# A change to a kernel

A Trainium2 kernel in raw Bass. Each change is traced through the code before it is run; then its result is given, and at the end why.

## The inputs

From the reference program:

~~~python
D_MODEL = 1024
BATCH = 1
SEQ = 256
DEPTH = 2
N_EVEN = (DEPTH + 1) // 2
N_ODD = DEPTH // 2
NORM_EPS = 1e-6
HEAD_DIM = 64
ROPE_DIM = HEAD_DIM // 4
ROPE_THETA = 500000.0
MASK_NEG = -1e30
RWKV_HEADS = 8
RWKV_WIDTH = RWKV_HEADS * HEAD_DIM
RWKV_DECAY_RANK = 32
RWKV_A_RANK = 32
RWKV_GATE_RANK = 96
RWKV_GN_EPS = 64e-5
RWKV_COLS = 3 * RWKV_WIDTH + RWKV_DECAY_RANK + RWKV_A_RANK + RWKV_GATE_RANK
RWKV_SPLITS = [RWKV_WIDTH, 2 * RWKV_WIDTH, 3 * RWKV_WIDTH, 3 * RWKV_WIDTH + RWKV_DECAY_RANK, 3 * RWKV_WIDTH + RWKV_DECAY_RANK + RWKV_A_RANK]
NSA_Q_HEADS = 8
NSA_KV_HEADS = 2
NSA_GROUP = NSA_Q_HEADS // NSA_KV_HEADS
NSA_WIDTH = NSA_Q_HEADS * HEAD_DIM
NSA_KV_WIDTH = NSA_KV_HEADS * HEAD_DIM
NSA_COLS = NSA_WIDTH + 6 * NSA_KV_WIDTH + 3 * NSA_Q_HEADS
NSA_SPLITS = [NSA_WIDTH + i * NSA_KV_WIDTH for i in range(7)]
CMP_BLOCK = 32
CMP_STRIDE = 16
CMP_HIDDEN = 2 * HEAD_DIM
SLC_BLOCK = 64
SLC_TOPN = 16
SLC_Q_CHUNK = 64
WINDOW = 512
WIN_BLOCK = 128
~~~

## The kernel

This version passes the check below. Parts that the changes do not touch are left out, as marked.

~~~python
import math
import numpy as np
import concourse.bass as bass
from concourse import mybir
from contextlib import ExitStack
F32 = mybir.dt.float32
F32R = mybir.dt.float32r
U32 = mybir.dt.uint32
I32 = mybir.dt.int32
ALU = mybir.AluOpType
ACT = mybir.ActivationFunctionType
AX = mybir.AxisListType
P = 128
D = 1024
SEQ = 256
HALVES = SEQ // P
KD = D // P
BANK = 512
# ... lines 19 to 32 left out
MH = 32
# ... lines 34 to 36 left out
SSM_COLS = DI + XBC + MH
NXT = XBC // P
EXPERTS, EG, EPG, FH = 32, 4, 8, 512
CAP, CAP_S = 64, 32
# ... lines 41 to 47 stand in the diff
OVER_RING = 2
FIRST_KEY = 16384.0
def columns(spec):
    at, out = 0, {}
    for name, n in spec:
        out[name] = (at, n)
        at += n
    return out, at
CHK = 64
# ... lines 57 to 67 stand in the diff
                       ("rb0", 1), ("rb1", 1)])
ROWS, NROWS = columns([("mix0", D), ("ffn0", D), ("mix1", D), ("ffn1", D), ("final", D), ("gn_w", RW),
                       ("gn_b", RW), ("dt_bias", MH), ("a_log", MH)])
def shape_tables():
    c = np.zeros((P, NCONST), np.float32)
    def put(name, v):
        at, n = CONST[name]
# ... lines 75 to 90 left out
    put("slots", np.tile(np.arange(P) % CAP, (P, 1)))
    put("slots_s", np.tile(np.arange(P) % CAP_S, (P, 1)))
    e = np.arange(EXPERTS)
    put("key", np.tile(np.maximum(FIXED - e, 0) * FIRST_KEY - e, (P, 1)))
    put("scankeep", np.tile((np.arange(SEQ) % CHK != 0), (P, 1)))
# ... lines 96 to 112 left out
        self.key, self.n, self.new = key, 0, new
    def one(self, mark=None):
        self.n += 1
        if mark is not None:
            assert mark not in self.new, mark
            self.new[mark] = (self.key, self.n)
        return 1
def build(nc, a, known, new):
    ctx = ExitStack()
    sem = lambda name: ctx.enter_context(nc.semaphore(name))
    pe_done, act_done, dve_done, pool_done = sem("pe_done"), sem("act_done"), sem("dve_done"), sem("pool_done")
    sems = {"pe": pe_done, "act": act_done, "dve": dve_done, "pool": pool_done}
    E = {k: Count(k, new) for k in sems}
    PE, AC, DV, PO = E["pe"], E["act"], E["dve"], E["pool"]
    def at(*mark):
        who, n = known.get(mark, ("pe", 1))
# ... lines 129 to 142 stand in the diff
    def row_src(name):
        o, n = ROWS[name]
        return a["rows"][0:1, o:o + n].to_broadcast([P, n])
    turn = {"n": {}, "at": {}, "last": [None] * 8}
    def take(pe, *job, pool=tuple(range(8))):
        n = turn["n"].get(pool, 0)
        turn["n"][pool] = n + 1
        b = pool[n % len(pool)]
        if turn["last"][b] is not None:
            pe.wait_ge(*at("read", *turn["last"][b]))
        turn["last"][b] = job
        new[("bank",) + job] = ("pe", b)
        return bank[b]
    def bank_of(*job):
        return bank[known.get(("bank",) + job, ("pe", 0))[1]]
    def rep(ap, n, axis=1):
        ap = ap.unsqueeze(axis)
        shape = list(ap.shape)
        shape[axis] = n
# ... lines 162 to 189 stand in the diff
            if turns:
                nc.vector.tensor_scalar(diag[:, t, :], C("ident"), rstd[:, t:t + 1], None, ALU.mult).then_inc(
                    dve_done, DV.one(("u", tag, t)))
            else:
                nc.vector.tensor_scalar(hg[:, t, :], hg[:, t, :], rstd[:, t:t + 1], None, ALU.mult).then_inc(
                    dve_done, DV.one(("u", tag, t)))
    def turn_pe(pe, tag, hg, tiles, pool=tuple(range(8))):
        for t in range(HALVES):
            pe.wait_ge(*at("u", tag, t))
            for q in range(tiles // 4):
                b = take(pe, "turn", tag, t, q, pool=pool)
                for k in range(4):
                    i = nc.tensor.matmul(b[:, k * P:(k + 1) * P], hg[:, t, (4 * q + k) * P:(4 * q + k + 1) * P],
                                         diag[:, t, :], start=True, stop=True)
                i.then_inc(pe_done, PE.one(("turn", tag, t, q)))
    def turn_act(act, tag, dst, tiles):
        for t in range(HALVES):
            for q in range(tiles // 4):
                act.wait_ge(*at("turn", tag, t, q))
                nc.scalar.copy(dst[:, 4 * q:4 * q + 4, t * P:(t + 1) * P],
                               bank_of("turn", tag, t, q)[:, :].rearrange("p (k t) -> p k t", k=4)).then_inc(
                    act_done, AC.one(("read", "turn", tag, t, q)))
    s_ld = {n: sem("ld_" + n) for n in ("x", "small", "gain", "w0", "w1", "w2", "par", "nsaw", "wj", "out", "rw", "ident")}
# ... lines 213 to 215 left out
    def load(eng, name, dst, src):
        loads[name] += 16
        eng.dma_start(dst, src).then_inc(s_ld[name], 16)
    def load_gain(sp, tag):
        n = NORMS.index(tag)
        if n:
            sp.wait_ge(*at("hg", NORMS[n - 1], 1))
        load(sp, "gain", gain[:, :], row_src(tag))
    def load_router(sp, layer):
        load(sp, "rw", rw[:, :, :], a["router"][layer].rearrange("(k p) n -> p k n", p=P))
    class Area:
        def __init__(self, at):
            self.at = at
        def __call__(self, name, shape, dt=F32):
            lo = self.at
            self.at = lo + 32 * (-(-4 * math.prod(shape[1:]) // 32))
            assert self.at <= AREA_END, name
            return nc.alloc_sbuf_tensor_at(name, shape, dt, offset=lo)
# ... lines 234 to 246 stand in the diff
    count, caps = moe("count", [P, EXPERTS]), moe("caps", [P, EXPERTS])
    over = moe("over", [P, 4])
# ... lines 249 to 268 stand in the diff
    raw_main = [sem(f"m_raw{c}") for c in range(NSLOT)]
    raw_over = [[sem(f"o{layer}_raw{c}") for c in range(OVER_RING * CHUNKS)] for layer in range(2)]
    moe_srcs = [[a[n][layer].rearrange("e (p k) f -> e p (k f)", p=P) for n in ("moe_w_gate", "moe_w_up", "moe_w_down")]
                for layer in range(2)]
    def load_chunk(sp, layer, e, c, slot, landed):
        src, half = (moe_srcs[layer][c % 2], c // 2) if c < 4 else (moe_srcs[layer][2], c - 4)
        sp.dma_start(raw[:, slot, :], src[bass.ds(e, 1), :, half * DC:(half + 1) * DC].rearrange(
            "e p n -> p (e n)")).then_inc(landed, 16)
    def load_matrix(sp, layer, e, m, slot, landed):
        sp.dma_start(raw[:, slot:slot + 2, :].rearrange("p s n -> p (s n)"),
                     moe_srcs[layer][m][bass.ds(e, 1), :, :].rearrange("e p n -> p (e n)")).then_inc(landed, 16)
# ... lines 280 to 302 left out
    def main_piece(layer, s, c):
        n = unit_of(s, c)
        landed, count = LANDED[layer, n]
        return n % NSLOT, raw_main[landed], count
    hyb = Area(AREA)
# ... lines 308 to 328 left out
    ss, std, rstd = (hyb(n, [P, HALVES]) for n in ("ss", "std", "rstd"))
# ... lines 330 to 342 left out
    hyb_carried = hyb.slots()
# ... lines 344 to 346 left out
    uT = hyb("uT", [P, KD, SEQ])
    qk = hyb("qk", [P, HALVES, 2 * HEADS, HD])
    bon = hyb("bon", [P, HALVES, HEADS])
    st8 = hyb("st8", [P, HALVES, HEADS])
    hyb_half = hyb.slots()
# ... lines 352 to 357 stand in the diff
    w1 = front[:, :].rearrange("p (l m) -> p l m", m=P)
    ar = front[:, 0:2 * D].rearrange("p (c x s) -> p c x s", c=4, x=2)
    vt = front[:, 2 * D:3 * D].rearrange("p (t d) -> p t d", t=HALVES)
    kt = front[:, 3 * D:4 * D].rearrange("p (t d) -> p t d", t=HALVES)
# ... lines 362 to 364 left out
    akr, xr_, wu = (ring_[:, 2 * D * i:2 * D * (i + 1)].rearrange("p (n x s) -> p n x s", n=SL, x=2) for i in range(3))
# ... lines 366 to 375 left out
    S = dd[:, :, :].rearrange("p j (c s) -> p j c s", c=4)
# ... lines 377 to 394 left out
    LAST = LEVELS[-1]
# ... lines 396 to 398 left out
    at64 = lambda q: slice(CHK * q, CHK * q + CHK)
    head = lambda e, c: slice((2 * c + e) * HD, (2 * c + e + 1) * HD)
    chunk = lambda t, q: slice(t * P + CHK * q, t * P + CHK * (q + 1))
    tok = lambda t: slice(t * P, (t + 1) * P)
    with nc.Block(name="hyb", no_gpsimd_drain=True) as block:
        @block.sync
        def _(sp):
# ... lines 406 to 412 stand in the diff
            load(sp, "par", par[0:W_RANK, 0:RW], a["rwkv_w_up"][0])
            load(sp, "par", par[W_RANK:W_RANK + A_RANK, 0:RW], a["rwkv_a_up"][0])
            load(sp, "par", par[0:G_RANK, RW:2 * RW], a["rwkv_g_up"][0])
            load(sp, "par", gn_w, row_src("gn_w"))
            load(sp, "par", gn_b, row_src("gn_b"))
            for x, n in enumerate("kv"):
                load(sp, "nsaw", w2[:, x, :], a["nsa_w2_" + n][0])
                load(sp, "nsaw", pe_[HD * x:HD * x + HD, :], a["pe_" + n])
            load_router(sp, 0)
            load_gain(sp, "ffn0")
            sp.wait_ge(*at("turn", "mix0", 1, 1))
# ... lines 424 to 442 left out
        def _(dve):
            V = nc.vector
            def go(ins, *mark):
                ins.then_inc(dve_done, DV.one(mark or None))
# ... lines 447 to 505 left out
            def compressed_out(t):
# ... lines 507 to 510 left out
                did(V.tensor_tensor(mixn[:, t, :], mixn[:, t, :], otmp[:, :], ALU.add), "cmpout", t)
# ... lines 512 to 514 left out
            nc.vector.memset(eps_n[:, 3:4], 0.0)
            nc.vector.memset(z[:, :, 0:1], 0.0)
            nc.vector.memset(zlo[:, :, 0:1], 0.0).then_inc(dve_done, DV.one(("consts",)))
# ... lines 518 to 524 stand in the diff
            dve.wait_ge(*at("read", "nsa", 1, 1))
            trig = [rep(C(n).rearrange("p (t d) -> p t d", t=HALVES), 2 * HEADS, 2) for n in ("cos", "sin")]
            rope(qk[:, :, :, :], *trig,
                 [rp[:, i].rearrange("p t (n d) -> p t n d", d=ROPE_HALF) for i in range(4)], "rope")
            dve.wait_ge(s_ld["nsaw"], 16 * 6)
# ... lines 530 to 554 left out
                go(V.tensor_tensor_scan(cum[:, c, :], C("scankeep"), dcy[:, c, :], 0.0, ALU.mult, ALU.add))
# ... lines 556 to 572 left out
            for e in range(2):
                dve.wait_ge(*at("sc", e))
                for t in range(HALVES):
                    go(V.scalar_tensor_tensor(out=pc[:, e, t], in0=bank_of("sc", e)[
                        :, 4 * NCMP * t:4 * NCMP * (t + 1)].rearrange("p (m c) -> p m c", m=4), scalar=SCALE,
                        in1=rep(cpen[:, t, :], 4), op0=ALU.mult, op1=ALU.add), *(("read", "sc", e) if t else ()))
# ... lines 579 to 617 left out
            go(V.tensor_tensor(tri, tri, rep(C("ident64"), SL), ALU.add), "tri0")
# ... lines 619 to 629 left out
            go(V.tensor_tensor(triT, triT, rep(C("ident64"), SL), ALU.add), "triT0")
# ... lines 631 to 699 left out
                    go(V.tensor_tensor(mt[:, j - 1], both[:, :, 1, :], rep(C("ident64"), 4), ALU.add), "mt", j)
# ... lines 701 to 707 left out
                did(V.tensor_tensor(S[:, j + 1], gs[:, j - 1], rep(scl[:, :, j], HD, 2), ALU.mult), "S", j + 1)
# ... lines 709 to 716 left out
            for t in range(HALVES):
                rows = slice(0, P) if t else slice(CHK, P)
# ... lines 719 to 742 left out
        def _(act):
# ... lines 744 to 746 left out
            act.wait_ge(s_ld["x"], 16)
            A.copy(junk[:, 0:1], h[:, 0, 0:1]).then_inc(act_done, AC.one())
# ... lines 749 to 756 left out
            def exps(i):
                t, br, g = UNITS[i]
                act.wait_ge(*at("nmx", i))
                for n in range(GQ):
                    s = pr[:, i % 2, n, 0:P * (t + 1)]
                    o = 2 * (n % 2) + n // 2
                    A.activation(s, s, ACT.Exp, bias=nmx[:, i, n:n + 1], accum_out=den[:, i, o:o + 1]).then_inc(
# ... lines 764 to 855 left out
            def products_read(l):
                for g in range(2):
# ... lines 858 to 860 left out
                    A.copy(prod[:, HEADS * g:HEADS * g + HEADS, :],
                           bank_of("prod", l, g)[:, :].rearrange("p (c s) -> p c s", s=CHK)).then_inc(
# ... lines 863 to 922 left out
        def _(pe):
            T = nc.tensor
            left, right = (0, 1, 2, 3), (4, 5, 6, 7)
            ident = C("ident")
            def weights(g):
                pe.wait_ge(s_ld[f"w{g % 2}"], 16 * (g // 2 + 1))
# ... lines 929 to 936 left out
            def by_channels(g, kind, j):
                w = weights(g)
                b = take(pe, "feat", kind, j, pool=left)
                for c in range(2):
                    for k in range(KD):
                        i = T.matmul(b[:, c * SEQ:(c + 1) * SEQ], w[:, k, (2 * j + c) * P:(2 * j + c + 1) * P],
                                     uT[:, k, :], start=(k == 0), stop=(k == KD - 1))
# ... lines 944 to 946 left out
            def turned(job, cols, pool):
                b = take(pe, *job, pool=pool)
                for n, x in enumerate(cols):
                    i = T.transpose(b[:, n * P:(n + 1) * P], x, ident)
# ... lines 951 to 957 stand in the diff
            by_tokens(1, 512)
            new[("group", 1)] = ("pe", PE.n)
# ... lines 960 to 962 left out
            for x, (o, m) in enumerate(LO):
                b = take(pe, "lo", x, pool=left)
                for k in range(KD):
# ... lines 966 to 1057 left out
            for t in range(HALVES):
                for m in range(4):
                    for e in range(2):
                        i = T.matmul(bs[e][:, (4 * t + m) * NCMP:(4 * t + m + 1) * NCMP], qT[at64(e), m, tok(t)],
                                     kcT[at64(e), m // 2, :], start=True, stop=True)
                        if t and m == 3:
                            i.then_inc(pe_done, PE.one(("sc", e)))
# ... lines 1065 to 1190 left out
            for t in range(HALVES):
                pe.wait_ge(*at("read", "dTT", LAST, t))
# ... lines 1193 to 1276 left out
            pe.wait_ge(s_ld["w2"], 32)
# ... lines 1278 to 1282 left out
            pe.wait_ge(s_ld["wj"], 64)
            for t in range(HALVES):
# ... lines 1285 to 1287 left out
                for c in range(2):
                    for k in range(4):
                        i = T.matmul(js[t][c][:, :], srcr[:, k, tok(t)], wo_r[k][:, c * BANK:(c + 1) * BANK],
                                     start=False, stop=(k == 3))
# ... lines 1292 to 1297 stand in the diff
    TURNS = (BIG - FIXED) // 2
    MAIN_PLAN = "L" * (FIXED // 2) + "SL" * TURNS + "S" * ((EXPERTS - BIG) // 2 - TURNS)
    OVER_PLAN = "L" * (OVER // 2)
# ... lines 1301 to 1306 left out
    main_pass = Pass("m")
    over_pass = [Pass("o0"), Pass("o1")]
    def experts(layer, then):
        tag = f"ffn{layer}"
        new[("h", tag, 0)] = new[("h", tag, 1)] = ("dve", DV.n)
# ... lines 1312 to 1318 stand in the diff
        def router_act(act):
            S = nc.scalar
            norm_act(act, tag, junk_, ss_, std_)
            warm_table(act, ACT.Exp)
            turn_act(act, tag, uT_, KD)
            act.wait_ge(*at("logits", tag))
            S.activation(lgT[:, :], bank_of("logits", tag)[:, 0:SEQ], ACT.Identity, bias=FT(f"rb{layer}")).then_inc(
                act_done, AC.one(("read", "logits", tag)))
            act.wait_ge(*at("de", tag))
            for t in range(HALVES):
                S.activation(gex[:, t, :], bank_of("folded", tag)[:, t * LG:t * LG + EG], ACT.Exp, bias=ngm[:, t:t + 1],
                             accum_out=gsum[:, t:t + 1]).then_inc(act_done, AC.one())
            S.activation(de[:, :], de[:, :], ACT.Exp).then_inc(act_done, AC.one(("rexp", tag)))
# ... lines 1332 to 1357 stand in the diff
        def router_dve(dve):
            V = nc.vector
            def go(ins, *mark):
                ins.then_inc(dve_done, DV.one(mark or None))
            def did(ins, *mark):
# ... lines 1363 to 1368 stand in the diff
            dve.wait_ge(*at("folded", tag))
            lg = bank_of("folded", tag)[:, 0:HALVES * LG].rearrange("p (t c) -> p t c", t=HALVES)
# ... lines 1371 to 1400 left out
            dve.wait_ge(*at("rank", tag))
            did(V.tensor_copy(rank[:, :, :], bank_of("rank", tag)[:, 0:HALVES * EXPERTS].rearrange(
                "p (t e) -> p t e", t=HALVES)), "read", "rank", tag)
        def weights_dve(dve):
            V = nc.vector
            def go(ins):
                ins.then_inc(dve_done, DV.one())
# ... lines 1408 to 1413 left out
        def counts_dve(dve):
# ... lines 1415 to 1418 left out
            dve.wait_ge(*at("count", tag))
            counted = bank_of("count", tag)[:, 0:EXPERTS]
            did(V.scalar_tensor_tensor(out=key[:, 0, :], in0=counted, scalar=float(EXPERTS), in1=C("key"), op0=ALU.mult,
                                       op1=ALU.add))
# ... lines 1423 to 1431 left out
        def main_sync(sp, ps, b0, first, last):
# ... lines 1433 to 1435 left out
            for n in range(first, last):
# ... lines 1437 to 1439 left out
                elif n % CHUNKS == 0:
                    if s == FIXED:
                        sp.wait_ge(ps.s["order"], layer + 1)
                    e = ordered_expert(sp, seq, s)
                if whole(n):
                    if n % 2 == 0:
                        sp.wait_ge(ps.s["used"], max(freed(n), freed(n + 1)))
                        load_matrix(sp, layer, e, n % CHUNKS // 2, n % NSLOT, raw_main[n % NSLOT])
                else:
                    sp.wait_ge(ps.s["used"], freed(n))
                    load_chunk(sp, layer, e, c, n % NSLOT, raw_main[n % NSLOT])
        def over_sync(sp, ps, b0, tau):
            for s in range(OVER):
# ... lines 1453 to 1455 left out
                for c in range(CHUNKS):
                    if s >= OVER_RING:
                        sp.wait_ge(ps.s["used"], USES * (b0 + s - OVER_RING) + FREED[c])
                    slot = over_slot(s, c)
                    load_chunk(sp, layer, e, c, slot, raw_over[layer][slot - OVER_SLOT])
            sp.wait_ge(ps.s["used"], USES * (b0 + OVER))
            sp.sem_inc(ps.s["ring"], 1)
        def act_pass(act, ps, b0, p0, plan):
            S = ps.s
            def evict_x(half, gathered, taken, t, small):
                act.wait_ge(S[gathered], p0 + t + 1)
                dst, n = (xg_s, CAP_S) if small else (xg, CAP)
                nc.scalar.copy(dst[:, :, 4 * half:4 * half + 4, :].rearrange("p x k s -> p k x s"),
                               bank[SIDE_BANK][:, 0:8 * n].rearrange("p (k x s) -> p k x s", k=4, x=2)).then_inc(
# ... lines 1470 to 1472 left out
            def run(t):
                small, next_small, first, last = pair_of(plan, t)
                n, to = (CAP_S, sg_s) if small else (CAP, sg[:, :, :])
                for odd in range(2):
                    e = t * 2 + odd
                    act.wait_ge(S["used"], USES * (b0 + e) + 2)
                    nc.scalar.copy(gus[:, :, :], bank[GU_BANK][:, :].rearrange("p (q j) -> p j q", j=4)).then_inc(
                        S["gus"], 1)
                    act.wait_ge(S["turned"], b0 + e + 1)
# ... lines 1482 to 1488 left out
        def dve_pass(dve, ps, b0, p0, plan, table, s0, sorts, rank):
# ... lines 1490 to 1494 left out
            def select(ids, small):
                to, slots = (sel_s, C("slots_s")[:, 0:CAP_S]) if small else (sel, C("slots")[:, 0:CAP])
# ... lines 1497 to 1504 left out
                        i = V.tensor_scalar(selw[:, t, x, :], C("slots_s") if small else C("slots"),
                                            rank[:, t, bass.ds(ids[x], 1)], comb[:, t, bass.ds(ids[x], 1)],
                                            ALU.is_equal, ALU.mult)
                i.then_inc(S["selw"], 1)
            def sort():
# ... lines 1510 to 1524 left out
                dve.wait_ge(S["order"], layer + 1)
# ... lines 1526 to 1534 left out
                dve.wait_ge(S["tiles"], layer + 1)
# ... lines 1536 to 1544 left out
            def run(t):
                small, next_small, first, last = pair_of(plan, t)
                n, gated, out = (CAP_S, sg_s, aT_s) if small else (CAP, sg[:, :, :], aT[:, :, :])
                for odd in range(2):
                    e = t * 2 + odd
                    dve.wait_ge(S["silu"], b0 + e + 1)
                    V.tensor_tensor(out, bank[TURN_BANK][:, 0:8 * n].rearrange("p (j x) -> p j x", j=4)[:, :, n:2 * n],
                                    gated, ALU.mult).then_inc(S["act"], 1)
                    if not odd:
                        dve.wait_ge(S["misc"], p0 + t + 1)
                        V.tensor_copy(selT[:, :, :], bank[SIDE_BANK][:, :].rearrange("p (x t) -> p x t", x=2)).then_inc(
                            S["pt"], 1)
                        if not last:
                            ids = [ordered_expert(dve, table, s0 + t * 2 + 2 + x) for x in range(2)]
                            dve.wait_ge(S["gb"], p0 + t + 1)
                            select(ids, next_small)
                            weigh(ids, next_small)
                    dve.wait_ge(S["used"], USES * (b0 + e + 1))
                    V.tensor_copy(ys[:, :], bank[Y_BANK][:, :]).then_inc(S["y"], 1)
            for t in range(len(plan)):
                run(t)
        def pe_pass(pe, ps, b0, p0, plan, piece, opens, closes):
            S = ps.s
            T = nc.tensor
            def gather(half, done, small):
# ... lines 1570 to 1574 left out
                i.then_inc(S[done], 1)
# ... lines 1576 to 1581 left out
            def misc(t):
# ... lines 1583 to 1588 left out
                i.then_inc(S["misc"], 1)
            def project(odd, t, at_piece):
                for k in range(KD):
# ... lines 1592 to 1599 left out
                    if k % 4 == 3:
                        i.then_inc(S["used"], 1)
            def project_s(odd, t, at_piece):
                if not odd:
                    pe.wait_ge(S["xb"], p0 + t + 1)
                for half in range(2):
# ... lines 1606 to 1616 left out
                    i.then_inc(S["used"], 1)
# ... lines 1618 to 1625 left out
            def down(at_piece):
                for c in (4, 5):
# ... lines 1628 to 1635 left out
                    i.then_inc(S["used"], 1)
            def down_s(at_piece):
                for half in range(2):
                    slot, landed, count_ = at_piece(4 + half)
                    pe.wait_ge(landed, count_)
                    for n in range(2):
                        for jj in range(2):
                            c = 2 * n + jj
                            i = T.matmul(bank[Y_BANK][CAP_S * c:CAP_S * c + CAP_S, :], aT_s[:, 2 * half + jj, :],
# ... lines 1645 to 1655 stand in the diff
            gather_a(0, plan[0] == "S")
            gather_b(0, plan[0] == "S")
            def run(t):
                small, next_small, first, last = pair_of(plan, t)
                pe.wait_ge(S["xa"], p0 + t + 1)
                for odd in range(2):
                    e = t * 2 + odd
                    at_piece = lambda c: piece(2 * t + odd, c)
                    (project_s if small else project)(odd, t, at_piece)
# ... lines 1665 to 1671 stand in the diff
                        misc(t)
                    elif not last:
                        gather_a(t + 1, next_small)
                    pe.wait_ge(S["act"], b0 + e + 1)
                    (down_s if small else down)(at_piece)
                    if odd and not last:
                        gather_b(t + 1, next_small)
# ... lines 1679 to 1685 stand in the diff
        cut, cut2 = base + 2 * CUT, base2 + CUT
        done = base + EXPERTS
        ov = over_pass[layer]
# ... lines 1689 to 1693 left out
        with nc.Block(name="experts" + tag, no_gpsimd_drain=True) as block:
            @block.sync
            def _(sp):
# ... lines 1697 to 1700 left out
                sp.wait_ge(main_pass.s["tiles"], layer + 1)
# ... lines 1702 to 1705 left out
            def _(act):
# ... lines 1707 to 1709 left out
                router_act(act)
                act_pass(act, main_pass, base, base2, FIRST_PLAN)
                act.wait_ge(main_pass.s["tiles"], layer + 1)
# ... lines 1713 to 1718 stand in the diff
                    dve.wait_ge(main_pass.s["sc"], cut)
                    nc.vector.tensor_copy(over[:, :], over[:, :]).then_inc(ov.s["shift"], 1)
                    dve_pass(dve, ov, (tau - 1) * OVER, (tau - 1) * (OVER // 2), OVER_PLAN, ranked, 0,
                             False, later)
                    dve.wait_ge(ov.s["sc"], tau * OVER)
                    nc.vector.tensor_scalar(later[:, :, :], later[:, :, :], float(CAP), None, ALU.subtract).then_inc(
                        ov.s["caps"], 1)
                    dve.wait_ge(ov.s["caps"], tau)
                router_dve(dve)
                dve_pass(dve, main_pass, base, base2, FIRST_PLAN, seq, 0, True, rank)
# ... lines 1729 to 1739 stand in the diff
                    def piece(s, c):
                        slot = over_slot(s, c)
                        return slot, raw_over[layer][slot - OVER_SLOT], ((tau - 1) * (OVER // OVER_RING) + s // OVER_RING + 1) * 16
                    pe.wait_ge(ov.s["shift"], tau)
                    pe_pass(pe, ov, (tau - 1) * OVER, (tau - 1) * (OVER // 2), OVER_PLAN, piece, False, False)
                router_pe(pe)
                pe_pass(pe, main_pass, base, base2, FIRST_PLAN, lambda s, c: main_piece(layer, s, c), True, False)
                pe.wait_ge(main_pass.s["tiles"], layer + 1)
# ... lines 1748 to 1763 stand in the diff
    ring = mam("ring", [P, 4, 2, BW])
    ss2, std2, rstd2 = (mam(n, [P, HALVES]) for n in ("ss2", "std2", "rstd2"))
    dtv = mam("dtv", [P, HALVES, MH])
    ad = mam("ad", [P, HALVES, MH])
    acs = mam("acs", [P, HALVES, 2, MH])
    csT = mam("csT", [2 * MH, SEQ])
    mam_scanned = mam.slots()
    zs = mam("zs", [P, DI // P, SEQ])
# ... lines 1772 to 1776 left out
    u2 = front2[:, 0:2 * D].rearrange("p (t d) -> p t d", t=HALVES)
    junk2 = front2[:, 3 * D:4 * D]
    xt, xdt = (front2[:, 2 * D * i:2 * D * (i + 1)].rearrange("p (b t d) -> p b t d", b=2, t=HALVES) for i in range(2))
    HPG = MH // GROUPS
# ... lines 1781 to 1785 left out
    ring0 = {n: loads[n] for n in loads}
    def load_group(sp, n):
# ... lines 1788 to 1799 stand in the diff
    new[("h", "mix1", 0)] = new[("h", "mix1", 1)] = ("dve", DV.n)
    with nc.Block(name="ssm", no_gpsimd_drain=True) as block:
        @block.sync
        def _(sp):
            load_router(sp, 1)
            load_gain(sp, "ffn1")
# ... lines 1806 to 1808 left out
            for g in range(GROUPS):
# ... lines 1810 to 1815 left out
                if g == 2:
                    load_ahead(sp, 1, 5, mam_projected)
                    sp.wait_ge(*at("ssmy", MH // 2 - 1))
# ... lines 1819 to 1822 left out
        def _(pool):
            G = nc.gpsimd
            pool.wait_ge(*at("dtok"))
            for g in range(GROUPS):
                if g >= 2:
                    pool.wait_ge(*at("used", 4 * g - 5))
# ... lines 1829 to 1835 left out
        def _(dve):
            V = nc.vector
            def go(ins, *mark):
                ins.then_inc(dve_done, DV.one(mark or None))
# ... lines 1840 to 1857 left out
            def decays(i):
                if i >= 4:
                    dve.wait_ge(*at("used", i - 4))
# ... lines 1861 to 1883 left out
            def normed(g):
                dve.wait_ge(*at("ysqrt", g))
                did(V.reciprocal(rs[:, :], rs[:, :]))
                for c in range(4 * g, 4 * g + 4):
                    go(V.scalar_tensor_tensor(out=xc[:, c, :], in0=xc[:, c, :], scalar=FT("ssm_norm")[:, c:c + 1],
# ... lines 1889 to 1894 stand in the diff
                go(V.tensor_tensor(dtv[:, t, :], bank_of("dt", t)[:, 0:MH], mpar[:, 0:MH], ALU.add), "read", "dt", t)
            dve.wait_ge(dve_done, DV.n)
            did(V.tensor_scalar(ad[:, :, :], dtv[:, :, :], 0.0, None, ALU.max))
            go(V.scalar_tensor_tensor(out=dtv[:, :, :], in0=ad[:, :, :], scalar=-2.0, in1=dtv[:, :, :],
                                      op0=ALU.mult, op1=ALU.add), "nabs")
            conv(0)
            dve.wait_ge(*at("ln1p"))
            did(V.tensor_tensor(dtv[:, :, :], dtv[:, :, :], ad[:, :, :], ALU.add), "dtok")
# ... lines 1903 to 1974 left out
        def _(act):
# ... lines 1976 to 2003 left out
            def square(g):
# ... lines 2005 to 2007 left out
                A.activation(sq2[:, :, :], xc[:, 4 * g:4 * g + 4, :], ACT.Square).then_inc(
# ... lines 2009 to 2018 left out
            act.wait_ge(s_ld["small"], ring0["small"] + 48)
            act.wait_ge(*at("nabs"))
            A.activation(dtv[:, :, :], dtv[:, :, :], ACT.Exp).then_inc(act_done, AC.one())
            A.activation(mpar[:, MH:2 * MH], mpar[:, MH:2 * MH], ACT.Exp).then_inc(act_done, AC.one())
# ... lines 2023 to 2086 left out
        def _(pe):
            T = nc.tensor
            ident = C("ident")
            def project(n, j):
                kind, g = MG[n]
                pe.wait_ge(s_ld[f"w{n % 3}"], ring0[f"w{n % 3}"] + 16 * (n // 3 + 1))
# ... lines 2093 to 2115 left out
            def pair(i):
# ... lines 2117 to 2128 left out
                new[("used", i)] = ("pe", PE.n)
            def total(g):
                pe.wait_ge(*at("square", g))
                b = take(pe, "sum", g)
# ... lines 2133 to 2139 stand in the diff
                b = take(pe, "dt", t)
                for k in range(KD):
                    i = T.matmul(b[:, 0:MH], uT2[:, k, t * P:(t + 1) * P], wdt[:, k, :], start=(k == 0),
                                 stop=(k == KD - 1))
# ... lines 2144 to 2150 left out
            T.matmul(b[:, MH:2 * MH], C("upto"), ad[:, 1, :], start=False, stop=True).then_inc(
# ... lines 2152 to 2209 left out
            def joined(g):
                pe.wait_ge(*at("yn", 4 * g + 3))
                pe.wait_ge(s_ld[("wj", "par")[g % 2]], ring0[("wj", "par")[g % 2]] + 16 * (g // 2 + 1))
                for t in range(HALVES):
                    for c in range(2):
                        for k in range(4):
                            i = T.matmul(js[t][c][:, :], xc[:, 4 * g + k, t * P:(t + 1) * P],
                                         wo2[:, g % 2, k, c * BANK:(c + 1) * BANK], start=(g == 0 and k == 0),
# ... lines 2218 to 2222 left out
            joined(0)
            total(3)
# ... lines 2225 to 2231 stand in the diff
        o_f = sb(fin, "o_f", [P, HALVES, D])
        new[("h", "final", 0)] = new[("h", "final", 1)] = ("dve", DV.n)
        with nc.Block(name="final", no_gpsimd_drain=True) as block:
            @block.sync
            def _(sp):
                for t in range(HALVES):
                    sp.wait_ge(*at("u", "final", t))
                    load(sp, "out", a["out"][0, t * P:(t + 1) * P, :], o_f[:, t, :])
# ... lines 2240 to 2247 left out
def kernel(**inputs):
# ... lines 2249 to 2253 left out
    rows = _np.zeros((1, NROWS), _np.float32)
# ... lines 2255 to 2265 left out
    for name, key in (("w0", "rwkv_w0"), ("a0", "rwkv_a0"), ("k_k", "rwkv_k_k"), ("k_a", "rwkv_k_a"),
                      ("r_k", "rwkv_r_k"), ("b1_k", "nsa_b1_k"), ("b1_v", "nsa_b1_v"), ("conv_w", "ssm_conv_w"),
                      ("conv_b", "ssm_conv_b"), ("ssm_norm", "ssm_norm_w")):
# ... lines 2269 to 2289 left out
        at, _ = FEAT[f"rb{i}"]
# ... lines 2291 to 2293 left out
    for last in (False, True):
# ... lines 2295 to 2302 left out
~~~

## The check

Each version is built for the chip and then run in the instruction-level simulator with its race detector on. The run must end, and the outputs must be finite and agree with the reference within bounds. A version can fail by a data race, a semaphore race, a deadlock, NaN or inf, wrong values, a read of memory that it has not written, or a refusal by the build. The simulator fills memory that was never written with NaN and refuses most reads of bytes that still belong to an earlier tile. The race detector takes semaphore waits and drains, with what follows from them, as order. Queue order serves between TensorE's matmuls and transposes, except in the row-tile case below; on another engine it does not order a compute instruction's write after an earlier compute instruction's read, whatever the distance. It also counts as data races, when nothing orders them, two engines on one PSUM bank and 32-partition quadrant, reads included; two matmuls from different row tiles of one tiling mode into one bank and quadrant; and two Pool instructions in which different Q7 cores both read or both write the same 16 partitions, the cores being counted from each operand's start partition. A wait on an engine's compute instruction covers its earlier compute instructions. Most reads of SBUF or PSUM bytes last written under another tensor's name are refused, padding included.

## Change 1, to the kernel above

~~~diff
--- before.py
+++ after.py
@@ -41,7 +41,7 @@
 E0, LG, LW = 8, 40, 64
 DC = 2048
 CHUNKS = 6
-NSLOT = 21
+NSLOT = 24
 FIXED = -(-NSLOT // CHUNKS)
 BIG = 10
 OVER = FIXED + 16
@@ -57,11 +57,11 @@
 NCHK = SEQ // CHK
 LEVELS = range(1, 6)
 CONST, NCONST = columns([("ident", 128), ("before", 128), ("upto", 128), ("ones", 128),
-                         ("headones", 2), ("headsum", 32), ("headspread", 512), ("ident64", CHK), ("slots", 128),
-                         ("slots_s", 128), ("key", 32),
-                         ("scankeep", 256), ("strict_upto", 2 * CHK),
+                         ("ident64", CHK), ("slots", 128), ("slots_s", 128), ("key", 32),
+                         ("headones", 2), ("headsum", 32), ("headspread", 512), ("scankeep", 256), ("strict_upto", 2 * CHK),
                          ("causal", 256), ("cmpok", 30), ("cos", 16), ("sin", 16), ("ccos", 8), ("csin", 8),
                          ("lev0", CHK), ("levT", 6 * CHK)])
+SHARED = CONST["headones"][0]
 FEAT, NFEAT = columns([("mu", 12), ("mu_wa", 1), ("mu_g", 1), ("w0", 4), ("a0", 4), ("k_k", 4),
                        ("k_a", 4), ("r_k", 4), ("b1_k", 1), ("b1_v", 1), ("conv_w", 4 * NXT), ("conv_b", NXT),
                        ("ssm_d", DI // P), ("ssm_norm", DI // P),
@@ -129,14 +129,15 @@
         return sems[who], n
     def sb(stack, name, shape, dt=F32):
         return stack.enter_context(nc.sbuf_tensor(name, shape, dt))
-    bank = [ctx.enter_context(nc.psum_tensor(f"bank{i}", [P, BANK], F32)) for i in range(8)]
-    h = sb(ctx, "h", [P, HALVES, D])
-    cst = sb(ctx, "cst", [P, NCONST])
+    sums = ctx.enter_context(nc.psum_tensor("sums", [P, HALVES, D], F32))
+    bank = [ctx.enter_context(nc.psum_tensor(f"bank{i}", [P, BANK], F32)) for i in range(4)]
+    bank += [sums[:, i // 2, (i % 2) * BANK:(i % 2 + 1) * BANK] for i in range(4)]
+    cst = sb(ctx, "cst", [P, SHARED])
     feat = sb(ctx, "feat", [P, NFEAT])
     eps_n = sb(ctx, "eps_n", [P, 4])
     def C(name, rows=P):
         o, n = CONST[name]
-        return cst[0:rows, o:o + n]
+        return cst[0:rows, o:o + n] if o < SHARED else cst_hyb[0:rows, o - SHARED:o - SHARED + n]
     def FT(name, rows=P):
         o, n = FEAT[name]
         return feat[0:rows, o:o + n]
@@ -162,28 +163,38 @@
         return ap.to_broadcast(shape)
     warm = sb(ctx, "warm", [P, 16])
     warmed = [0]
-    diag = sb(ctx, "diag", [P, HALVES, P])
-    gain = sb(ctx, "gain", [P, D])
-    rw = sb(ctx, "rw", [P, KD, LW])
     NORMS = ("mix0", "ffn0", "mix1", "ffn1", "final")
     def warm_table(act, func):
         n = warmed[0]
         warmed[0] += 1
         nc.scalar.activation(warm[:, n:n + 1], eps_n[:, 3:4], func)
+    def residual(tag, t):
+        return (sums if tag in ("mix1", "final") else h)[:, t, :]
     def norm_act(act, tag, junk, ss, std):
-        for t in range(HALVES):
+        from_sums = tag in ("mix1", "final")
+        for t in (1, 0) if from_sums else (0, 1):
             act.wait_ge(*at("h", tag, t))
-            nc.scalar.activation(junk[:, :], h[:, t, :], ACT.Square, accum_out=ss[:, t:t + 1]).then_inc(
+            if from_sums and t == 0:
+                act.wait_ge(*at("hg", tag, 0))
+            nc.scalar.activation(junk[:, :], residual(tag, t), ACT.Square, accum_out=ss[:, t:t + 1]).then_inc(
                 act_done, AC.one(("ss", tag, t)))
             act.wait_ge(act_done, AC.n)
             nc.scalar.activation(std[:, t:t + 1], ss[:, t:t + 1], ACT.Sqrt, scale=1.0 / D, bias=eps_n[:, 0:1]).then_inc(
                 act_done, AC.one(("std", tag, t)))
     def norm_dve(dve, tag, std, rstd, hg, turns=True):
+        def weighted(t):
+            dve.wait_ge(*at("h", tag, t))
+            nc.vector.tensor_tensor(hg[:, t, :], residual(tag, t), gain[:, :], ALU.mult).then_inc(
+                dve_done, DV.one(("hg", tag, t)))
         dve.wait_ge(s_ld["gain"], 16 * (NORMS.index(tag) + 1))
+        from_sums = tag in ("mix1", "final")
+        if from_sums:
+            weighted(0)
+            dve.wait_ge(*at("ss", tag, 1))
+            weighted(1)
         for t in range(HALVES):
-            dve.wait_ge(*at("h", tag, t))
-            nc.vector.tensor_tensor(hg[:, t, :], h[:, t, :], gain[:, :], ALU.mult).then_inc(
-                dve_done, DV.one(("hg", tag, t)))
+            if not from_sums:
+                weighted(t)
             dve.wait_ge(*at("std", tag, t))
             nc.vector.reciprocal(rstd[:, t:t + 1], std[:, t:t + 1]).then_inc(dve_done, DV.one())
             dve.wait_ge(dve_done, DV.n)
@@ -234,13 +245,15 @@
         def slots(self):
             return (self.at - AREA) // SLOT_BYTES
     AREA, AREA_END, SLOT_BYTES = 32 * (-(-nc.sbuf_base // 32)), nc.sbuf_usable_end, 4 * DC
+    h = Area(AREA)("h", [P, HALVES, D])
+    ux = Area(AREA)("ux", [P, HALVES, KD, P])
+    AREA += 32 * (-(-4 * HALVES * D // 32))
     ring_area = Area(AREA)
     raw = ring_area("raw", [P, NSLOT, DC])
     hg_, uT_ = (Area(AREA + (NSLOT - 2 + i) * SLOT_BYTES) for i in range(2))
     hg_, uT_ = hg_("hg", [P, HALVES, D]), uT_("uT", [P, KD, SEQ])
     junk_ = Area(AREA + (NSLOT - 1) * SLOT_BYTES)("junk", [P, D])
     moe = Area(ring_area.at)
-    ux = moe("ux", [P, HALVES, KD, P])
     comb, rank, hit, later = (moe(n, [P, HALVES, EXPERTS]) for n in ("comb", "rank", "hit", "later"))
     tiles_f, tiles_i = moe("tf", [P, 1]), moe("ti", [P, 1], I32)
     key = moe("key", [P, EXPERTS // 8, EXPERTS])
@@ -249,20 +262,26 @@
     high = moe("high", [P, 8])
     ranked, seq = moe("ranked", [P, EXPERTS], U32), moe("seq", [P, EXPERTS], I32)
     ss_, std_, rstd_ = (moe(n, [P, HALVES]) for n in ("ss", "std", "rstd"))
-    lgT = moe("lgT", [P, SEQ])
     top, etop = (moe(n, [P, HALVES, 8]) for n in ("top", "etop"))
     topi, etopi = (moe(n, [P, HALVES, 8], U32) for n in ("topi", "etopi"))
     pen, gex = (moe(n, [P, HALVES, EG]) for n in ("pen", "gex"))
+    mpar = Area(moe.at)("mpar", [P, 2 * MH])
     le = moe("le", [P, HALVES, EXPERTS])
     gsum, ngm, de = (moe(n, [P, HALVES]) for n in ("gsum", "ngm", "de"))
     w01 = moe("w01", [P, HALVES, 2])
     hits = moe("hits", [P, 2, HALVES, EXPERTS])
+    wdt = Area(moe.at)("wdt", [P, KD, MH])
     sel = moe("sel", [P, HALVES, 2, CAP])
+    gain = Area(moe.at + 4 * 2 * KD * CAP_S)("gain", [P, D])
+    xg = moe("xg", [P, 2, KD, CAP])
     selw = moe("selw", [P, HALVES, 2, P])
-    xg = moe("xg", [P, 2, KD, CAP])
     selT = moe("selT", [P, 2, SEQ])
+    rw = Area(moe.at)("rw", [P, KD, LW])
     gus = moe("gus", [P, 4, P])
-    sg, aT = moe("sg", [P, 4, CAP]), moe("aT", [P, 4, CAP])
+    lgT = Area(moe.at)("lgT", [P, SEQ])
+    sg = moe("sg", [P, 4, CAP])
+    diag = Area(moe.at)("diag", [P, HALVES, P])
+    aT = moe("aT", [P, 4, CAP])
     ys = moe("ys", [P, BANK])
     NCHUNK = EXPERTS * CHUNKS
     FREED = (1, 1, 2, 2, 3, 4)
@@ -352,6 +371,7 @@
     mixr = hyb("mixr", [P, HALVES, RW])
     amt, dcy = R4("amt"), R4("dcy")
     wr = hyb("wr", [P, 2, KD, BANK])
+    cst_hyb = hyb("cst_hyb", [P, NCONST - SHARED])
     flat = lambda ap, *dims: ap.rearrange("p " + " ".join(dims) + " -> p (" + " ".join(dims) + ")")
     u = front[:, 0:2 * D].rearrange("p (t d) -> p t d", t=HALVES)
     junk = front[:, 3 * D:4 * D]
@@ -406,7 +426,8 @@
             load(sp, "x", h[:, :, :], a["x"][0].rearrange("(t p) d -> p t d", p=P))
             load(sp, "ident", cst[:, 0:P], a["tables"][:, 0:P])
             load_gain(sp, "mix0")
-            load(sp, "small", cst[:, P:], a["tables"][:, P:])
+            load(sp, "small", cst[:, P:], a["tables"][:, P:SHARED])
+            load(sp, "small", cst_hyb[:, :], a["tables"][:, SHARED:])
             load(sp, "small", feat[:, :], a["feat"])
             for g in range(2):
                 load(sp, f"w{g}", wr[:, g, :, 0:GRP[g][1]], w_hyb[:, :, GRP[g][0]:GRP[g][0] + GRP[g][1]])
@@ -518,7 +539,7 @@
             dve.wait_ge(s_ld["ident"], 16)
             dve.wait_ge(s_ld["x"], 16)
             norm_dve(dve, "mix0", std, rstd, u)
-            dve.wait_ge(s_ld["small"], 32)
+            dve.wait_ge(s_ld["small"], 48)
             ok = C("cmpok").rearrange("p (t n) -> p t n", t=HALVES)
             go(V.tensor_scalar(cpen[:, :, :], ok, 1.0, 1e30, ALU.subtract, ALU.mult))
             did(V.tensor_tensor(rkw[:, :, :], rep(C("headones"), 4), rep(FT("r_k"), 2, 2), ALU.mult), "rkw")
@@ -951,7 +972,7 @@
                 i.then_inc(pe_done, PE.one(job))
             turn_pe(pe, "mix0", u, KD)
             pe.wait_ge(s_ld["ident"], 16)
-            pe.wait_ge(s_ld["small"], 32)
+            pe.wait_ge(s_ld["small"], 48)
             pe.wait_ge(*at("read", "turn", "mix0", 1, 1))
             by_tokens(0, 512)
             new[("group", 0)] = ("pe", PE.n)
@@ -1292,6 +1313,7 @@
                     i.then_inc(pe_done, PE.one(("join", "hyb", t, c)))
     GU_BANK, TURN_BANK, Y_BANK, SIDE_BANK = 0, 1, 2, 3
     USES = 4
+    FREE = (GU_BANK, TURN_BANK, Y_BANK, SIDE_BANK)
     ACC = (4, 5, 6, 7)
     EVENTS = ("used", "sel", "selw", "ga", "gb", "misc", "xa", "xb", "pt", "gus", "turned", "silu", "act", "y", "sc", "shift",
               "order", "caps", "tiles", "ring")
@@ -1312,7 +1334,6 @@
         ids = C("slots")[:, 0:EXPERTS]
         def router_sync(sp):
             load_ahead(sp, layer, ahead[layer], NSLOT - 2)
-            load_gain(sp, NORMS[2 * layer + 2])
             sp.wait_ge(*at("uhi", tag, 1))
             sp.wait_ge(*at("logits", tag))
             load_ahead(sp, layer, NSLOT - 2, NSLOT)
@@ -1332,26 +1353,32 @@
             warm_table(act, ACT.Silu)
         def router_pe(pe):
             T = nc.tensor
-            turn_pe(pe, tag, hg_, KD, pool=ACC)
+            for t in range(HALVES):
+                pe.wait_ge(*at("h", tag, t))
+                for n in range(2):
+                    i = T.matmul(bank[ACC[2 * t + n]][:, :], C("ident"), h[:, t, n * BANK:(n + 1) * BANK], start=True,
+                                 stop=False)
+            i.then_inc(pe_done, PE.one(("opened", tag)))
+            turn_pe(pe, tag, hg_, KD, pool=FREE)
             pe.wait_ge(s_ld["rw"], 16 * (layer + 1))
             pe.wait_ge(*at("read", "turn", tag, 1, 1))
-            b = take(pe, "logits", tag, pool=ACC)
+            b = take(pe, "logits", tag, pool=(GU_BANK,))
             for k in range(KD):
                 lo = LW * (k % 2)
                 i = T.matmul(b[lo:lo + LW, 0:SEQ], rw[:, k, :], uT_[:, k, :], start=(k < 2), stop=(k >= KD - 2))
             i.then_inc(pe_done, PE.one(("logits", tag)))
             pe.wait_ge(*at("read", "logits", tag))
-            b = take(pe, "folded", tag, pool=ACC)
+            b = take(pe, "folded", tag, pool=(TURN_BANK,))
             for t in range(HALVES):
                 i = T.matmul(b[:, t * LG:(t + 1) * LG], lgT[:, t * P:(t + 1) * P], C("ident64")[:, 0:LG], start=True,
                              stop=True)
             i.then_inc(pe_done, PE.one(("folded", tag)))
             pe.wait_ge(*at("hit", tag))
-            b = take(pe, "rank", tag, pool=ACC)
+            b = take(pe, "rank", tag, pool=(SIDE_BANK,))
             T.matmul(b[:, 0:HALVES * EXPERTS], C("before"), hit[:, :, :], start=True, stop=False)
             T.matmul(b[:, EXPERTS:2 * EXPERTS], C("ones"), hit[:, 0, :], start=False, stop=True).then_inc(
                 pe_done, PE.one(("rank", tag)))
-            b = take(pe, "count", tag, pool=ACC)
+            b = take(pe, "count", tag, pool=(Y_BANK,))
             for t in range(HALVES):
                 i = T.matmul(b[:, 0:EXPERTS], C("ones"), hit[:, t, :], start=(t == 0), stop=(t == HALVES - 1))
             i.then_inc(pe_done, PE.one(("count", tag)))
@@ -1363,6 +1390,7 @@
                 go(ins, *mark)
                 dve.wait_ge(dve_done, DV.n)
             norm_dve(dve, tag, std_, rstd_, hg_)
+            dve.wait_ge(*at("opened", tag))
             for t in range(HALVES):
                 go(V.tensor_scalar(ux[:, t], hg_[:, t, :].rearrange("p (q k) -> p k q", k=KD), rstd_[:, t:t + 1], None,
                                    ALU.mult), "uhi", tag, t)
@@ -1645,11 +1673,11 @@
                                          raw[:, slot, jj * D + n * BANK:jj * D + (n + 1) * BANK],
                                          start=(half == 0), stop=(half == 1))
                     i.then_inc(S["used"], 1)
-            def scatter(x, start, stop=False):
+            def scatter(x, stop=False):
                 for t in range(HALVES):
                     for n in range(2):
                         i = T.matmul(bank[ACC[2 * t + n]][:, :], selT[CAP * n:CAP * n + CAP, x, t * P:(t + 1) * P],
-                                     ys[CAP * n:CAP * n + CAP, :], start=start, stop=stop)
+                                     ys[CAP * n:CAP * n + CAP, :], start=False, stop=stop)
                 i.then_inc(S["sc"], 1)
             if opens:
                 pe.wait_ge(*at("uhi", tag, 1))
@@ -1665,7 +1693,7 @@
                     if not first or odd:
                         pe.wait_ge(S["pt"], p0 + t + odd)
                         pe.wait_ge(S["y"], b0 + e)
-                        scatter(1 - odd, opens and first)
+                        scatter(1 - odd)
                     pe.wait_ge(S["gus"], b0 + e + 1)
                     turned(small)
                     if not odd:
@@ -1679,7 +1707,7 @@
             for t in range(len(plan)):
                 run(t)
             pe.wait_ge(S["y"], b0 + 2 * len(plan))
-            scatter(1, False, closes)
+            scatter(1, closes)
         base = main_pass.seen
         base2 = base // 2
         main_pass.seen += EXPERTS
@@ -1713,6 +1741,7 @@
                 more(act, body)
                 act_pass(act, main_pass, cut, cut2, LAST_PLAN)
                 warm_table(act, ACT.Sqrt)
+                act.wait_ge(main_pass.s["sc"], done)
             @block.vector
             def _(dve):
                 def body(tau):
@@ -1729,11 +1758,6 @@
                 more(dve, body)
                 dve_pass(dve, main_pass, cut, cut2, LAST_PLAN, seq, 2 * CUT, False, rank)
                 dve.wait_ge(main_pass.s["sc"], done)
-                for t in range(HALVES):
-                    for n in range(2):
-                        nc.vector.tensor_tensor(h[:, t, n * BANK:(n + 1) * BANK], bank[ACC[2 * t + n]][:, :],
-                                                h[:, t, n * BANK:(n + 1) * BANK], ALU.add).then_inc(
-                            dve_done, DV.one())
             @block.tensor
             def _(pe):
                 def body(tau):
@@ -1748,16 +1772,12 @@
                 more(pe, body)
                 pe_pass(pe, main_pass, cut, cut2, LAST_PLAN, lambda s, c: main_piece(layer, 2 * CUT + s, c), False, True)
         turn["last"] = [None] * 8
-    side = Area(moe.at)
-    wdt = side("wdt", [P, KD, MH])
-    mpar = side("mpar", [P, 2 * MH])
     mam = Area(AREA)
     BW = 3 * P
-    LAST = NCHUNK % NSLOT
+    assert NCHUNK % NSLOT == 0
+    wr2 = mam("wr2", [P, 3, KD, BANK])
     uT2 = mam("uT2", [P, KD, SEQ])
     xr = mam("xr", [P, 4, 2, SEQ + 3])
-    mam.at = AREA + LAST * SLOT_BYTES
-    wr2 = mam("wr2", [P, 3, KD, BANK])
     mam_projected = mam.slots()
     front2 = mam("front2", [P, 4 * D])
     cb = mam("cb", [P, GROUPS, BW])
@@ -1788,12 +1808,18 @@
         kind, g = MG[n]
         c0 = BANK * g + (DI if kind == "x" else 0)
         load(sp, f"w{n % 3}", wr2[:, n % 3, :, :], w_ssm[:, :, c0:c0 + BANK])
+    def gain_ahead(sp, b0, tag):
+        sp.wait_ge(main_pass.s["misc"], (b0 + EXPERTS) // 2)
+        load_gain(sp, tag)
     def mixer_ahead(sp, b0):
-        sp.wait_ge(main_pass.s["used"], USES * (b0 + EXPERTS - 3) + 2)
+        sp.wait_ge(main_pass.s["used"], USES * (b0 + EXPERTS - 3))
+        sp.wait_ge(main_pass.s["gb"], (b0 + EXPERTS) // 2)
         load(sp, "small", wdt[:, :, :], w_ssm[:, :, DI + XBC:DI + XBC + MH])
         for i, name in enumerate(("dt_bias", "a_log")):
             load(sp, "small", mpar[:, i * MH:(i + 1) * MH], row_src(name))
-        for n in range(3):
+        load_group(sp, 0)
+        gain_ahead(sp, b0, "mix1")
+        for n in range(1, 3):
             load_group(sp, n)
     ahead = [hyb_half, mam_gated]
     experts(0, mixer_ahead)
@@ -1889,6 +1915,8 @@
                                               in1=rs[:, :], op0=ALU.mult, op1=ALU.mult), "yn", c)
             V.memset(xr[:, :, :, 0:3], 0.0).then_inc(dve_done, DV.one(("xr0",)))
             norm_dve(dve, "mix1", std2, rstd2, u2)
+            for t in range(HALVES):
+                go(V.tensor_copy(h[:, t, :], sums[:, t, :]), "read", "sums", t)
             dve.wait_ge(s_ld["small"], ring0["small"] + 48)
             for t in range(HALVES):
                 dve.wait_ge(*at("dt", t))
@@ -2133,7 +2161,10 @@
                 for k in range(4):
                     i = T.matmul(b[:, 0:SEQ], C("ones"), sq2[:, k, :], start=(k == 0), stop=(k == 3))
                 i.then_inc(pe_done, PE.one(("sum", g)))
-            turn_pe(pe, "mix1", u2, KD)
+            for t in range(HALVES):
+                for n in range(2):
+                    turn["last"][ACC[2 * t + n]] = ("sums", t)
+            turn_pe(pe, "mix1", u2, KD, pool=FREE)
             pe.wait_ge(s_ld["small"], ring0["small"] + 48)
             pe.wait_ge(*at("read", "turn", "mix1", 1, 1))
             for t in range(HALVES):
@@ -2225,7 +2256,7 @@
             joined(1)
             joined(2)
             joined(3)
-    experts(1, lambda sp, b0: None)
+    experts(1, lambda sp, b0: gain_ahead(sp, b0, "final"))
     with ExitStack() as fin:
         junk_f = sb(fin, "junk_f", [P, D])
         ss_f, std_f, rstd_f = (sb(fin, n, [P, HALVES]) for n in ("ss_f", "std_f", "rstd_f"))
~~~

### Trace

1. Hunks in order.
- `NSLOT` 21 to 24; `FIXED = -(-24 // 6)` stays 4.
- `CONST` reordered; `SHARED` = 4·128+64+128+128+32 = 864 columns.
- Banks 4 to 7 become slices of one PSUM tensor `sums`; `cst` shrinks; `C` splits between `cst` and `cst_hyb`.
- `h`, `diag`, `gain`, `rw` leave the stack allocator; the norms of "mix1" and "final" read `sums`.
- `h` and `ux` share the bytes at the old `AREA`; `mpar`, `wdt`, `gain`, `rw`, `lgT`, `diag` alias `moe` buffers.
- One more "small" load in hyb; two waits 32 to 48.
- The router opens ACC banks with an identity matmul of `h`; router jobs move to banks 0 to 3; DVE waits "opened".
- `scatter` always `start=False`; ACT waits `sc`; the DVE add into `h` is removed.
- `wr2` moves to `AREA`; `mixer_ahead` waits change; `gain_ahead` added.
- ssm copies `sums` to `h`; `turn["last"]` seeded with "sums".

2. Aliases, bytes per partition, counted from `sel` = 0. `sel` 2·2·64·4 = 1024, `wdt` 8·32·4 = 1024 on it. `xg` 1024 to 5120; `gain` starts 4·2·8·32 = 2048 into `xg`: 3072 to 7168, covering the upper half of `xg` and all of `selw` (5120 to 7168). `selT` 7168 to 9216. `rw` 2048 on `gus` 2048. `lgT` 1024 on `sg`. `diag` 1024 on `aT`. `mpar` 256 on `le` 256. The ring is 24·8192 = 196608, plus `h` 8192 = 204800; `moe` adds about 18.4 KiB, `cst` 3456. Against this: +24576 ring, minus `ux` 8192, `diag`, `gain`, `rw`, `lgT` 8192, `wdt` and `mpar` 1280, `cst` 1274·4 = 5096; net about +1.8 KiB. `NFEAT` and the limit `nc.sbuf_usable_end` are not printed, so the total cannot be formed.

3. Does `rw` survive? `load_router(sp, 0)` in hyb writes the `gus` bytes, which hyb does not use unless its area reaches past the ring; the hyb sizes are left out. `load_router(sp, 1)` opens the ssm block after the experts block. The logits matmul reads `rw`; ACT writes `gus` after `act.wait_ge(S["used"], ... + 2)`, a later TensorE increment, and matmuls complete in program order by the Trainium skill, "PSUM — Partial Sum Buffer". Ordered.

4. `h` against `ux`. ACT reads `h` (Square), DVE reads it ("hg"), PE reads it ("opened"). DVE writes `ux` after `at("std", tag, t)` for both t (covering ACT's Squares), `dve.wait_ge(dve_done, DV.n)` and the new `at("opened", tag)`. All three readers are covered. In ssm `tensor_copy(h[:, t, :], sums[:, t, :])` rewrites all of `h` under its name before ffn1 reads it.

5. ACC accumulation. Each of banks 4 to 7 gets one `start=True` identity matmul over all 128 partitions and 512 columns; router jobs use `FREE` only, so no later `start=True` clears those bits. Scatter adds, the last with `stop=closes`. Readers in ssm and final follow the waits on `sc` reaching `done` on ACT and DVE. Entry hazards in layer 0: hyb's last reads of banks 4 to 7, DVE's of "qs" and ACT's of "turnr", come before mark "h", which PE waits on.

6. ACT and DVE on `sums`. t=0 is banks 4, 5; t=1 banks 6, 7. ACT: Square(1), "ss" 1, waits "hg" 0, Square(0). DVE: `weighted(0)`, waits "ss" 1, `weighted(1)`. Concurrent pairs touch different banks. The copies into `h` follow `norm_dve`, which waited "std" 0 and 1. No cycle: "hg" 0 needs only gain, "ss" 1 needs only "h". PE `take("dt", t)` has n=0,1 in the default pool or later indices; banks 4 to 7 wait on "read sums". The conflict question closes.

7. Router banks under `FREE`. Turns take banks 1,2,3,0; logits bank 0 waits the read of turn (1,1); folded bank 1, rank bank 3, count bank 2. The pass then writes these banks without `take`. Gather writes bank 3 after DVE's `sel`, and "read rank" ends `router_dve` with `did`; ordered provided gather waits `sel` (left out). Bank 0: ACT's logits read precedes folded, which PE waited for. Bank 1: read by ACT (`gex`, after "de") and DVE, as before; `turned` follows `S["gus"]`, a later ACT increment. Bank 2: `counts_dve` reads `counted`; `down` for expert 0 follows `S["act"]`, from DVE in `run(0)`. Where `counts_dve` is called is left out; `sort` precedes `run` in the text.

8. `gain_ahead`: waits `misc` = (0+32)/2 = 16, the last pair. `MAIN_PLAN` = "LL" + "SL"·3 + "S"·(11−3): 16 pairs, ending small. `misc` 16 is a PE increment after gather and `project` of the earlier pairs and after reading `selw`. The last pair's odd expert still reads `xg_s` after `misc`. If `xg_s` is 2·8·32·4 = 2048 bytes at the start of `xg`, the offset clears it exactly; its definition is left out. DVE's `weigh` for pair 15 precedes that `misc`. The old gain reader is "hg" ffn, waited in `load_gain`. Gain "ffn0" loaded in hyb, "ffn1" in ssm, are read in `norm_dve` before `xg` and `selw` are written: `selw` on DVE later, `xg` by ACT after gathers. Gain counts: mix0 16, ffn0 32, mix1 48, ffn1 64, final 80, each load chained by an "hg" wait.

9. `wdt` on `sel`: waits `gb` 16, the last gather. `mpar` on `le`: router-only data, last read on DVE before `sel`. Both are read in ssm only.

10. `wr2` = 3·8·512·4 = 49152 bytes = slots 0 to 5. With 24 slots and 6 chunks, expert e uses slots 6·(e mod 4); 192 % 24 = 0 passes the assert. Expert 28 holds 0 to 5, 29 holds 6 to 11, 31 holds 18 to 23. `used` ≥ 4·29 = 116 means experts 0 to 28 have given all four increments. Slots 0 to 5 are free. `unit_of` and `OVER_SLOT` are left out; overflow passes finish before `LAST_PLAN`. Layer 1 restarts at slot 0.

11. `diag` on `aT`. Written by DVE in each norm with `turns` set, before `turn_pe` reads it; `aT` is written on DVE after "silu", which follows PE work after the turns. `lgT` on `sg`: PE reads it for folded before ACT's silu, ordered through `turned`. Each is rewritten under its name every layer.

12. "small" in hyb: three loads, 48. `ring0` is taken after `experts(0)`; the ssm wait `ring0["small"] + 48` against three loads in `mixer_ahead`: the text puts `ring0 = ...` before `experts(0, mixer_ahead)`, so the three loads count after it. ACT's hyb waits on "small" are not in the diff; ACT's use of `feat` follows PE results behind 48. Constants used outside hyb (ident, before, upto, ones, ident64, slots, slots_s, key) all lie below 864.

13. Weighing. No printed line yields a certain fault. The riskiest new access is the gain DMA over `xg` and `selw` during the last pair, closed by `sp.wait_ge(main_pass.s["misc"], (b0 + EXPERTS) // 2)` and the 2048-byte offset. Remaining risks are SBUF space, the unseen read of bank 2, and a name check on aliased bytes. A pass is expected.

Verdict before the run: it passes the check (chance of passing: 62 in 100).

### Result

The version passed the check. It also gave the right result on a Trainium2 chip.

## Why change 1 passed

A near version failed with a data race:

~~~text
PsumBankConflict: PSUM bank conflict (core 0): DVE READ(sums) and the earlier Activation READ(sums) both use PSUM bank 0, partitions 0-31, and nothing orders them: the earlier instruction is Activation instruction #246 and engine DVE is only synchronized with Activation instructions through #245.
Prior Instruction I-10036 : ACT Activation wait:S[dve_done]>=273 out=[dt.float32@front2_2532_set+3072:[[4096, 128], [1, 1024]], dt.float32@ss2_2535_set:[[2, 128], [1, 1]]] in=[dt.float32@sums_set:[[2048, 128], [1, 1024]], 0, 1, 0] func=ActivationFunctionType.Square  update:S[act_done]++1
[cut]
~~~

From that version to this one:

~~~diff
--- before.py
+++ after.py
@@ -172,6 +172,9 @@
         return (sums if tag in ("mix1", "final") else h)[:, t, :]
     def norm_act(act, tag, junk, ss, std):
-        for t in range(HALVES):
+        from_sums = tag in ("mix1", "final")
+        for t in (1, 0) if from_sums else (0, 1):
             act.wait_ge(*at("h", tag, t))
+            if from_sums and t == 0:
+                act.wait_ge(*at("hg", tag, 0))
             nc.scalar.activation(junk[:, :], residual(tag, t), ACT.Square, accum_out=ss[:, t:t + 1]).then_inc(
                 act_done, AC.one(("ss", tag, t)))
@@ -180,9 +183,17 @@
                 act_done, AC.one(("std", tag, t)))
     def norm_dve(dve, tag, std, rstd, hg, turns=True):
-        dve.wait_ge(s_ld["gain"], 16 * (NORMS.index(tag) + 1))
-        for t in range(HALVES):
+        def weighted(t):
             dve.wait_ge(*at("h", tag, t))
             nc.vector.tensor_tensor(hg[:, t, :], residual(tag, t), gain[:, :], ALU.mult).then_inc(
                 dve_done, DV.one(("hg", tag, t)))
+        dve.wait_ge(s_ld["gain"], 16 * (NORMS.index(tag) + 1))
+        from_sums = tag in ("mix1", "final")
+        if from_sums:
+            weighted(0)
+            dve.wait_ge(*at("ss", tag, 1))
+            weighted(1)
+        for t in range(HALVES):
+            if not from_sums:
+                weighted(t)
             dve.wait_ge(*at("std", tag, t))
             nc.vector.reciprocal(rstd[:, t:t + 1], std[:, t:t + 1]).then_inc(dve_done, DV.one())
~~~

The exposed place is the norm of "mix1" and "final", where ScalarE's Square and VectorE's `hg` product now both read `sums` in PSUM. Before the change both read `h` in SBUF, where these two engines' reads need no order. The deciding rule is in the check and in the Trainium skill, "PSUM — Partial Sum Buffer": two engines may not use one bank and quadrant at once, reads included. The message agrees with the page.

In the near version both engines took t = 0 first, and neither waited for the other's read. The message's earlier instruction, I-10036, is a Square of `sums` writing `ss2` and `front2` at +3072 = 3·D, which is `junk2`: the "mix1" norm, first half. VectorE was ordered only through #245, one short of #246. Its read is likely the `tensor_tensor` into `hg[:, 0, :]`; that part of the message is cut. "Bank 0" likely names the code's `bank[4]`, since `sums` is allocated first.

This version crosses the halves. ScalarE starts at t = 1, and `act.wait_ge(*at("hg", tag, 0))` holds Square(0) behind `weighted(0)`. `dve.wait_ge(*at("ss", tag, 1))` holds `weighted(1)` behind Square(1); a version lacking only that wait was not run. The later copies into `h` follow the "std" waits on both halves.

The trace in hindsight. The forecast was right. Step 6 decided it: both crossing waits were traced. Step 13 ranked the gain DMA above that place.

Step 2 is false in "`cst` 1274·4 = 5096; net about +1.8 KiB": the moved columns total 1712, or 6848 bytes, so the net is 24576 − 8192 − 8192 − 1280 − 6848 = +64 bytes. Step 12's "`ring0` is taken after `experts(0)`" is false; it is taken before, as the step itself then says.

Steps 3, 7, 8 and 10 rested on left-out lines (hyb sizes, gather waits, `misc`, `xg_s`, `unit_of`). The pass settles space, the bank 2 read and the name check for this run.

To carry over. When a tensor that ScalarE and VectorE both read moves from SBUF into PSUM, list both engines' reads by bank and quadrant and find what orders each pair that shares both (here a semaphore wait), even though neither writes.
